# A change to a kernel

A Trainium2 kernel in raw Bass. Each change is traced through the code before it is run; then its result is given, and at the end why.

## The inputs

From the reference program:

~~~python
D_MODEL = 1024
BATCH = 1
SEQ = 512
DEPTH = 1
HG_HEADS = 8
HG_DK = 128
HG_DV = 128
HG_CHUNK = 64
RET_HEADS = 4
RET_DK = 256
RET_DV = 512
RET_CHUNK = 128
ROPE_BASE = 10000.0
PEER_HEADS = 8
PEER_NKEYS = 128
PEER_N_EXPERTS = PEER_NKEYS * PEER_NKEYS
PEER_QDIM = 256
PEER_HALF = PEER_QDIM // 2
PEER_TOPK = 16
PEER_BLOCK = 128
NORM_EPS = 1e-6
IN_SIZES = (HG_HEADS * HG_DK, HG_HEADS * HG_DK, HG_HEADS * HG_DV, HG_HEADS * HG_DV,
            RET_HEADS * RET_DK, RET_HEADS * RET_DK, RET_HEADS * RET_DV, RET_HEADS * RET_DV,
            D_MODEL, D_MODEL)
IN_WIDTH = (2 * HG_HEADS * HG_DK + 2 * HG_HEADS * HG_DV + 2 * RET_HEADS * RET_DK
            + 2 * RET_HEADS * RET_DV + 2 * D_MODEL)
CHUNK = 64
Q_BLOCK = 128
MIX = D_MODEL
W_LRU = MIX // 2
LRU_BLOCKS = 8
LRU_BW = W_LRU // LRU_BLOCKS
LRU_C = 8.0
CONV_A = 4
SB_HEADS = 4
SB_DH = MIX // 4 // SB_HEADS
SB_W = SB_HEADS * SB_DH
DF_HEADS = 4
DF_DV = MIX // 4 // DF_HEADS
DF_DQK = DF_DV // 2
CONV_FF = 3
def setup_inputs(seed=0):
    out = dict(first_inputs(seed))
    for name, value in second_inputs(seed + 1).items():
        if name != "x":
            out[name + "_2"] = value
    return out
def setup_inputs(seed=0):
    import zlib
    import numpy as np
    out = dict(_drawn_inputs(seed))
    spreads = {}
    factors = {'hg_norm_w': 3.133,
     'norm1_g_2': 3.236,
     'conv_a_b_2': 8.264,
     'b_rgate_2': 35.489,
     'b_igate_2': 33.208,
     'lam_k1_2': 8.0,
     'subln_g_2': 28.252,
     'norm2_g_2': 11.278,
     'conv_ff_b_2': 23.251,
     'final_g_2': 22.973}
    for name, (base, spread) in spreads.items():
        noise = np.random.default_rng([zlib.crc32(name.encode()), seed]).standard_normal(out[name].shape)
        drawn = base * np.exp(spread * noise) if base else spread * noise
        out[name] = __import__('jax').numpy.asarray(drawn.astype(out[name].dtype))
    for name, factor in factors.items():
        out[name] = (out[name] * factor).astype(out[name].dtype)
    return out
~~~

## The kernel

This version passes the check below. Parts that the changes do not touch are left out, as marked.

~~~python
import numpy as np
import concourse.bass as bass
from concourse import mybir
F32 = mybir.dt.float32
F32R = mybir.dt.float32r
U32 = mybir.dt.uint32
ACT = mybir.ActivationFunctionType
ALU = mybir.AluOpType
AX = mybir.AxisListType
P = 128
D = 1024
T = 512
KT = D // P
TT = T // P
EPS = 1e-6
HG_HEADS, HG_DK = 8, 128
# ... lines 17 to 30 left out
LEVELS = [0, 64, 32, 16, 8, 4, 2, 1]
# ... lines 32 to 52 left out
class Count:
    def __init__(self, eng, passed):
        self.eng, self.passed, self.base, self.loops = eng, passed, {}, []
    def alone(self):
        if self.loops:
            self.eng.sem_inc(self.passed, 1)
    def due(self, sem, n=1, back=0):
        self.base[sem.name] = self.base.get(sem.name, 0) + n
        value = least = self.base[sem.name] - back
        for reg, deltas, first in self.loops:
            step = deltas.get(sem.name, 0)
            if step:
                value = value + reg * step
                least += step * first
        assert least >= 0 or isinstance(value, int), sem.name
        return max(value, 0) if isinstance(value, int) else value
    def once(self, body, *args):
        before = dict(self.base)
        body(*args)
        self.delta = {s: v - before.get(s, 0) for s, v in self.base.items() if v != before.get(s, 0)}
    def loop(self, first, end, body):
        start, delta = dict(self.base), self.delta
        self.alone()
        self.base = {s: v - first * delta.get(s, 0) for s, v in start.items()}
        with self.eng.Fori(first, end) as i:
            self.loops.append((i, delta, first))
            body(i)
            self.loops.pop()
        self.base = {s: v + (end - first) * delta.get(s, 0) for s, v in start.items()}
    def repeat(self, n, body):
        self.once(body, 0)
        if n > 1:
            self.loop(1, n, body)
def build(nc, x, weights, vectors, tables, keys, lru_gates, out):
    top = nc.sbuf_base + (-nc.sbuf_base) % 64
    limit = nc.sbuf_usable_end
    def place(name, shape, at, dtype=F32):
        size = int(np.prod(shape[1:])) * 4
        assert top + at + size <= limit, (name, top + at + size, limit)
        return nc.alloc_sbuf_tensor_at(name, shape, dtype, offset=top + at)
    KB = 1024
    w_raw = place("w_raw", [P, RAW, 1024], 0)
    w_hi = place("w_hi", [P, 2, 1024], 16 * KB, F32R)
    w_lo = place("w_lo", [P, 2, 1024], 24 * KB, F32R)
    h_hi = place("h_hi", [P, KT, T], 32 * KB, F32R)
    h_lo = place("h_lo", [P, KT, T], 48 * KB, F32R)
    X0 = 64 * KB
    resid = place("resid", [P, KT, T], X0)
# ... lines 101 to 109 left out
    tab = place("tab", [P, TAB["cos"][0]], TAB0)
    A0 = TAB0 + 4 * TAB["cos"][0]
    A0 += -A0 % 32
    def v(name, i=0, n=1):
        return vec[:, VEC[name][0] + i:VEC[name][0] + i + n]
    def t_(name):
        return tab[:, TAB[name][0]:TAB[name][0] + TAB[name][1]]
    hq_ = place("hg_q_then_o", [P, HG_HEADS, T], A0)
    rq = place("ret_q", [P, 8, T], A0 + 16 * KB)
    rk = place("ret_k", [P, 8, T], A0 + 32 * KB)
    hb = place("hg_log_decay", [P, HG_HEADS, T], A0 + 48 * KB)
    hk = place("hg_k", [P, HG_HEADS, T], A0 + 64 * KB)
# ... lines 122 to 131 stand in the diff
    skip = place("skip", [P, 1], W0 + 27 * KB)
    scan_keep = place("scan_keep", [P, T], W0 + 16 * KB)
    far_e = place("far_e", [P, 3, 128], W0 + 28 * KB)
    lev_e, lev_z = tmp, sq
    rv = place("ret_v_then_o", [P, TT, RET_HEADS * RET_DV], A0 + 48 * KB)
    rot_q = place("rot_q", [P, 2, T], W0)
    rot_k = place("rot_k", [P, 2, T], W0 + 4 * KB)
    ratt = place("ret_att", [P, TT * 512], W0 + 8 * KB)
    cos_sin = place("cos_sin", [P, 2, T], W0 + 16 * KB)
    rtmp = place("ret_tmp", [P, 2, T], W0 + 20 * KB)
    rvh = place("ret_head_v", [P, TT, RET_DV], X0)
    decay = place("decay", [P, RET_HEADS, T], X0 + 8 * KB)
    oh_hi = place("o_hg_hi", [P, 8, T], W0, F32R)
# ... lines 145 to 147 left out
    or_hi = place("o_ret_hi", [P, 16, T], W0, F32R)
# ... lines 149 to 158 left out
    top_u = place("top_u", [P, 16, TOPK], S1 + KB, U32)
    top_f = place("top_f", [P, 16, TOPK], S1 + 2 * KB)
    best_s = place("best_s", [P, PEER_HEADS, TOPK], S1 + 3 * KB)
    best_u = place("best_u", [P, CHOICES], S1 + 3 * KB + 512, U32)
    row_u = place("row_u", [P, 2, CHOICES], S1 + KB, U32)
# ... lines 164 to 193 left out
    bank = [nc.alloc_psum_tensor(f"bank{n}", [P, T], F32) for n in range(8)]
# ... lines 195 to 205 left out
    hi_split, split_done, hot_gated = (sem(n) for n in (
        "hi_split", "split_done", "hot_gated"))
    tile_done, pair_used, sq_used, lev_done, far_done, o_done = (sem(n) for n in (
        "tile_done", "pair_used", "sq_used", "lev_done", "far_done", "o_done"))
# ... lines 210 to 213 left out
    acc_read_act, acc_read_dve, tok_read = (sem(n) for n in (
        "acc_read_act", "acc_read_dve", "tok_read"))
    act_step, sq_done, root_done, bounds_exp, logf_done, head_ready = (sem(n) for n in (
        "act_step", "sq_done", "root_done", "bounds_exp", "logf_done", "head_ready"))
    far_q_exp, lev_exp, att_far, o_read, rvh_ready, ret_o_read = (sem(n) for n in (
# ... lines 219 to 225 left out
    dve_step, eps_set, ones_set, h_ready, bounds_shifted, f_done = (sem(n) for n in (
        "dve_step", "eps_set", "ones_set", "h_ready", "bounds_shifted", "f_done"))
    decay_done, far_e_ready, lev_diff, far_ready, lev_ready, lev_read = (sem(n) for n in (
# ... lines 229 to 249 left out
    def one(t, i):
        return t[:, bass.ds(i, 1), :].rearrange("p a n -> p (a n)")
# ... lines 252 to 256 left out
    def _(sp):
# ... lines 258 to 309 left out
        sp.wait_ge(final_done, c.due(final_done, KT))
# ... lines 311 to 313 left out
    def _(pool):
# ... lines 315 to 317 left out
        def split(slot):
            pair = slot % 2
            pool.wait_ge(raw_loaded[slot], c.due(raw_loaded[slot], 16))
            pool.wait_ge(tile_done, c.due(tile_done, 1, back=2))
            nc.gpsimd.tensor_tensor(w_hi[:, pair, :], w_raw[:, slot, :], one_col.to_broadcast((P, 1024)), ALU.mult).then_inc(hi_split, 1)
            pool.wait_ge(hi_split, c.due(hi_split))
            nc.gpsimd.tensor_tensor(w_lo[:, pair, :], w_raw[:, slot, :], f32(w_hi[:, pair, :]), ALU.subtract).then_inc(split_done, 1)
            pool.wait_ge(split_done, c.due(split_done))
# ... lines 326 to 347 left out
    def _(pe):
        c = Count(pe, pe_passed)
        mm = nc.tensor.matmul
        def settle():
            pe.wait_ge(acc_read_act, c.due(acc_read_act, 0))
            pe.wait_ge(acc_read_dve, c.due(acc_read_dve, 0))
            pe.wait_ge(tok_read, c.due(tok_read, 0))
        def three(out_, hi, lo, rhs_hi, rhs_lo, first, last):
            mm(out_, hi, rhs_hi, start=first, stop=False)
            mm(out_, hi, rhs_lo, start=False, stop=False)
            return mm(out_, lo, rhs_hi, start=False, stop=last)
        def tile_fm(p, rhs_hi, rhs_lo, acc, first=True, last=True):
            pe.wait_ge(split_done, c.due(split_done))
            for k in range(KT):
                col = slice(k * P, (k + 1) * P)
                ins = three(acc, w_hi[:, p, col], w_lo[:, p, col], rhs_hi[:, k, :], rhs_lo[:, k, :],
                            first and k == 0, last and k == KT - 1)
            ins.then_inc(tile_done, 1)
        def tiles_fm(n, rhs_hi, rhs_lo, read):
            def two(i):
                for p in range(2):
                    pe.wait_ge(read, c.due(read, 1, back=2))
                    tile_fm(p, rhs_hi, rhs_lo, bank[p][:])
# ... lines 371 to 374 left out
        def dense_tm(groups):
            settle()
            def group(g):
                pe.wait_ge(tok_read, c.due(tok_read, TT, back=TT))
                for j in range(4):
                    pe.wait_ge(split_done, c.due(split_done))
                    for k2 in range(2):
                        k = 2 * j + k2
                        col = slice(k2 * 512, k2 * 512 + 512)
                        for tt in range(TT):
                            tok = slice(tt * P, tt * P + P)
                            o = bank[2 + tt][:]
                            mm(o, h_hi[:, k, tok], w_hi[:, j % 2, col], start=k == 0, stop=False)
                            mm(o, h_hi[:, k, tok], w_lo[:, j % 2, col], start=False, stop=False)
                            ins = mm(o, h_lo[:, k, tok], w_hi[:, j % 2, col], start=False, stop=k == KT - 1)
                    ins.then_inc(tile_done, 1)
            c.repeat(groups, group)
        def norm():
            for k in range(KT):
                pe.wait_ge(sq_done, c.due(sq_done))
                mm(bank[7][:], ones[:], sq[:, k % 2, :], start=k == 0, stop=k == KT - 1).then_inc(sq_used, 1)
        pe.wait_ge(ones_set, c.due(ones_set))
        norm()
        pe.wait_ge(h_ready, c.due(h_ready, KT))
# ... lines 399 to 433 stand in the diff
            pe.wait_ge(rot_ready, c.due(rot_ready))
            for j in range(TT):
                pe.wait_ge(ret_att, c.due(ret_att, 1, back=2))
                for k in range(2):
                    ins = mm(bank[2 + j % 2][:, 0:T - j * P], rot_k[:, k, j * P:j * P + P], rot_q[:, k, j * P:T],
                             start=k == 0, stop=k == 1)
                ins.then_inc(ret_s_done, 1)
            pe.wait_ge(ret_att, c.due(ret_att, 0))
            pe.wait_ge(rvh_ready, c.due(rvh_ready))
            for m in range(4):
                pe.wait_ge(ret_o_read, c.due(ret_o_read, 1, back=2))
                for j in range(TT):
                    ins = mm(bank[4 + m % 2][:, j * P:T], rvh[:, j, m * P:m * P + P], ratt[:, j * 512:j * 512 + T - j * P],
                             start=j == 0, stop=j == TT - 1)
                ins.then_inc(ret_o_done, 1)
        c.repeat(RET_HEADS, ret_head)
        pe.wait_ge(ret_o_read, c.due(ret_o_read, 0))
        def hg_norm(i):
            for p in range(2):
                pe.wait_ge(sq_done, c.due(sq_done))
                mm(bank[2 + p][:], ones[:], sq[:, p, :], start=True, stop=True).then_inc(sq_used, 1)
        c.repeat(HG_HEADS // 2, hg_norm)
        def ret_norm(i):
            for m in range(4):
                pe.wait_ge(sq_done, c.due(sq_done))
                mm(bank[4][:], ones[:], sq[:, m % 2, :], start=m == 0, stop=m == 3).then_inc(sq_used, 1)
        c.repeat(RET_HEADS, ret_norm)
        dense_fm(8, h_hi, h_lo, acc_read_act)
        dense_fm(8, h_hi, h_lo, acc_read_act)
        pe.wait_ge(gated, c.due(gated, 8))
        dense_fm(8, oh_hi, oh_lo, acc_read_dve)
        dense_fm(8, h_hi, h_lo, acc_read_act)
        dense_fm(16, h_hi, h_lo, acc_read_act)
        pe.wait_ge(gated, c.due(gated, 16))
        settle()
        def two_deep(i):
            for n in range(2):
                pe.wait_ge(acc_read_dve, c.due(acc_read_dve, 1, back=2))
                tile_fm(0, or_hi[:, 0:8, :], or_lo[0], bank[n][:], last=False)
                tile_fm(1, or_hi[:, 8:16, :], or_lo[1], bank[n][:], first=False)
        c.repeat(4, two_deep)
        pe.wait_ge(h_ready, c.due(h_ready, KT))
        dense_fm(8, h_hi, h_lo, acc_read_dve)
        norm()
        pe.wait_ge(h_ready, c.due(h_ready, KT))
        dense_fm(16, h_hi, h_lo, acc_read_act)
        settle()
        pe.wait_ge(keys_in, c.due(keys_in, 16))
        for tt in range(TT):
            pe.wait_ge(score_read, c.due(score_read, 4, back=4))
            for n in range(16):
                ins = mm(bank[2 + n // 4][:, n % 4 * P:n % 4 * P + P], peer_q[:, n, tt * P:tt * P + P], sub_keys[:, n, :],
                         start=n % 4 == 0, stop=n % 4 == 3)
            ins.then_inc(score_done, 1)
        pe.wait_ge(score_read, c.due(score_read, 0))
        def turn():
            pe.wait_ge(chosen_done, c.due(chosen_done))
            for n in range(3):
                ins = nc.tensor.transpose(bank[6][:, n * P:n * P + P], chosen[:, n, :], t_("identity"))
            ins.then_inc(turned, 1)
        def gate_lot():
            def two(i):
                for p in range(2):
                    pe.wait_ge(hot_gated, c.due(hot_gated))
                    pe.wait_ge(gate_read, c.due(gate_read, 2, back=4))
                    for t in range(TOKENS_PER_BATCH):
                        ins = mm(bank[2 + 2 * p + t // 4][:, t % 4 * P:t % 4 * P + P], hot2[:, p, t, :], hot1[:, p, t, :],
                                 start=t % 4 == 0, stop=t % 4 == 3)
                    ins.then_inc(batch_done, 1)
# ... lines 503 to 511 left out
        def expert_values():
            for half in range(2):
                banks = [bank[(2 + half * 4 + m) % 8] for m in range(4)]
                pe.wait_ge(x_added, c.due(x_added, 4, back=8))
                pe.wait_ge(acc_read_act, c.due(acc_read_act, 0))
                def values(i, first, last):
                    for p in range(2):
                        pe.wait_ge(split_done, c.due(split_done))
                        for e in range(2):
                            pe.wait_ge(ew_ready, c.due(ew_ready))
                            for m in range(4):
                                col = slice(e * 512 + m * P, e * 512 + m * P + P)
                                ins = three(banks[m][:], w_hi[:, p, col], w_lo[:, p, col], ew_hi[:, e, :], ew_lo[:, e, :],
# ... lines 525 to 561 left out
        def sb_tails(h):
            pe.wait_ge(sb_sp_ready, c.due(sb_sp_ready, TT))
            for j in range(TT):
                pe.wait_ge(sb_tail_read, c.due(sb_tail_read, 1, back=2))
                acc = bank[j % 2]
                for j2 in range(j, TT):
                    ins = mm(acc[:, (j2 - j) * P:T - j * P], t_("later") if j2 == j else ones[:], sbw[:, j2, 0:T - j2 * P],
                             start=j2 == j, stop=j2 == TT - 1)
                ins.then_inc(sb_tail_done, 1)
        def sb_out(h):
# ... lines 572 to 574 left out
            for j in range(TT):
                ins = mm(bank[6][head_row(h), j * P:T], val2[:, j, h * 64:h * 64 + 64], sbw[:, j, 0:T - j * P],
# ... lines 577 to 584 left out
        def df_turn(h, i):
            pe.wait_ge(df_p_ready, c.due(df_p_ready))
            pe.wait_ge(df_pt_read, c.due(df_pt_read, 1, back=1))
            for j in range(i + 1):
                ins = nc.tensor.transpose(bank[4][:, j * P:j * P + P], dfp[:, j * P:j * P + P], t_("identity"))
            ins.then_inc(df_pt_done, 1)
        def df_out(h):
# ... lines 592 to 594 left out
            for j in range(TT):
                ins = mm(bank[7][head_row(h), j * P:T], val2[:, j, 256 + h * 64:256 + h * 64 + 64], dfpt[:, j, j * P:T],
                         start=j == 0, stop=j == TT - 1)
            ins.then_inc(df_o_done, 1)
        def df_squares(pair):
            pe.wait_ge(sq_done, c.due(sq_done))
            mm(bank[5][:], t_("halves"), sq[:, pair, :], start=True, stop=True).then_inc(sq_used, 1)
# ... lines 602 to 620 left out
        pe.wait_ge(h_ready, c.due(h_ready, KT))
# ... lines 622 to 624 left out
        def down(i, first, last):
            for p in range(2):
                pe.wait_ge(split_done, c.due(split_done))
                for n in range(KT):
                    col = slice(n * P, n * P + P)
                    ins = three(bank[n][:], w_hi[:, p, col], w_lo[:, p, col], one(ff_hi, i * 2 + p), one(ff_lo, i * 2 + p),
                                first and p == 0, last and p == 1)
                ins.then_inc(tile_done, 1)
        n = FF_TILES // 2
        c.once(down, 0, True, False)
        c.loop(1, n - 1, lambda i: down(i, False, False))
        c.once(down, n - 1, False, True)
        pe.wait_ge(down_read, c.due(down_read, KT))
        norm()
    @block.scalar
    def _(act):
        c = Count(act, act_passed)
        fn = nc.scalar.activation
        def fn_at(*args, **kw):
            c.alone()
            return fn(*args, **kw)
        def evac(n, where, func=ACT.Copy, scale=1.0, first=0):
            def two(i):
                for p in range(2):
                    act.wait_ge(tile_done, c.due(tile_done))
                    fn_at(one(where, i * 2 + (first + p)), bank[p][:], func, scale=scale).then_inc(acc_read_act, 1)
            c.repeat(n // 2, two)
        def evac_tm(groups, where):
            def group(g):
                act.wait_ge(tile_done, c.due(tile_done, 4))
                for tt in range(TT):
                    fn_at(where[:, tt, bass.ds(g * 512, 512)], bank[2 + tt][:], ACT.Copy).then_inc(tok_read, 1)
                    act.wait_ge(tok_read, c.due(tok_read))
            c.repeat(groups, group)
        def norm(src, width=D):
            for k in range(KT):
                act.wait_ge(sq_used, c.due(sq_used, 1, back=2))
                fn(sq[:, k % 2, :], src[:, k, :], ACT.Square).then_inc(sq_done, 1)
                act.wait_ge(sq_done, c.due(sq_done))
            act.wait_ge(sq_used, c.due(sq_used, 0))
            fn(rstd[:], bank[7][:], ACT.Sqrt, scale=1.0 / D, bias=eps[:]).then_inc(root_done, 1)
            act.wait_ge(root_done, c.due(root_done))
        act.wait_ge(x_in, c.due(x_in, 16))
        act.wait_ge(eps_set, c.due(eps_set))
        norm(resid)
        act.wait_ge(bounds_shifted, c.due(bounds_shifted))
        fn(tiny[:, 0:16], tiny[:, 0:16], ACT.Exp).then_inc(bounds_exp, 1)
        act.wait_ge(bounds_exp, c.due(bounds_exp))
        evac(8, hk, ACT.Sigmoid)
        evac(8, hq_, ACT.Copy, HG_DK ** -0.5)
        evac_tm(2, hv)
        act.wait_ge(f_done, c.due(f_done))
# ... lines 677 to 727 stand in the diff
        def ret_head(i):
            fn_at(rvh[:], rv[:, :, bass.ds(i * RET_DV, RET_DV)], ACT.Copy).then_inc(rvh_ready, 1)
            act.wait_ge(rvh_ready, c.due(rvh_ready))
            for m in range(4):
                act.wait_ge(ret_o_done, c.due(ret_o_done))
                fn_at(rv[:, m, bass.ds(i * RET_DV, T)], bank[4 + m % 2][:], ACT.Copy).then_inc(ret_o_read, 1)
                act.wait_ge(ret_o_read, c.due(ret_o_read))
        c.repeat(RET_HEADS, ret_head)
        def hg_norm(i):
            for p in range(2):
                fn_at(sq[:, p, :], one(hq_, i * 2 + p), ACT.Square).then_inc(sq_done, 1)
                act.wait_ge(sq_done, c.due(sq_done))
            for p in range(2):
                act.wait_ge(sq_used, c.due(sq_used))
                act.wait_ge(normed, c.due(normed, 1, back=2))
                fn(tmp[:, p, :], bank[2 + p][:], ACT.Sqrt, scale=1.0 / 128, bias=eps[:]).then_inc(root_done, 1)
                act.wait_ge(root_done, c.due(root_done))
        c.repeat(HG_HEADS // 2, hg_norm)
        def ret_norm(i):
            act.wait_ge(normed, c.due(normed, 0))
            for m in range(4):
                act.wait_ge(sq_used, c.due(sq_used, 1, back=2))
                fn_at(sq[:, m % 2, :], rv[:, m, bass.ds(i * RET_DV, T)], ACT.Square).then_inc(sq_done, 1)
                act.wait_ge(sq_done, c.due(sq_done))
            act.wait_ge(sq_used, c.due(sq_used, 0))
            fn(tmp[:, 0, :], bank[4][:], ACT.Sqrt, scale=1.0 / RET_DV, bias=eps[:]).then_inc(root_done, 1)
# ... lines 754 to 756 left out
        def silu(n):
            def two(i):
                for p in range(2):
                    act.wait_ge(tile_done, c.due(tile_done))
                    act.wait_ge(gated, c.due(gated, 1, back=2))
                    fn(sq[:, p, :], bank[p][:], ACT.Silu).then_inc(acc_read_act, 1)
                    act.wait_ge(acc_read_act, c.due(acc_read_act))
# ... lines 764 to 766 left out
        act.wait_ge(tile_done, c.due(tile_done, 8))
# ... lines 768 to 771 left out
        act.wait_ge(tile_done, c.due(tile_done, 16))
        act.dma_start(resid[:], x).then_inc(x_in, 16)
        act.wait_ge(tile_done, c.due(tile_done, 8))
# ... lines 775 to 777 left out
        for tt in range(TT):
            act.wait_ge(score_done, c.due(score_done))
            for n in range(4):
                fn(scores[:, tt, n * 4:n * 4 + 4, :].rearrange("p a n -> p (a n)"), bank[2 + n][:], ACT.Copy).then_inc(score_read, 1)
        def shares():
            act.wait_ge(best_shifted, c.due(best_shifted))
            fn(best_s[:], best_s[:], ACT.Exp).then_inc(best_exp, 1)
        def staged(lot):
            act.wait_ge(gates_out, c.due(gates_out, 16, back=16))
            def two(i):
                for p in range(2):
                    act.wait_ge(batch_done, c.due(batch_done))
                    for b in range(2):
                        t0 = i * (2 * TOKENS_PER_BATCH) + p * TOKENS_PER_BATCH + 4 * b
                        fn_at(stage[:, :, bass.ds(t0, 4)].rearrange("p k t -> p t k"),
                              bank[2 + 2 * p + b][:].rearrange("p (t k) -> p t k", k=NKEYS), ACT.Copy).then_inc(gate_read, 1)
# ... lines 794 to 808 left out
        def expert_values():
            for half in range(2):
                def values(i):
                    if half == 0:
                        act.wait_ge(weighted, c.due(weighted, 4))
                    for p in range(2):
                        for e in range(2):
                            if e == 0:
                                act.wait_ge(pair_used, c.due(pair_used, 1, back=1))
                            else:
                                act.wait_ge(tile_done, c.due(tile_done, 1, back=1))
# ... lines 820 to 887 left out
        def df_squares(pair):
            act.wait_ge(df_o_done, 2 * pair + 2)
            fn(dfo[:, pair, :], bank[7][:], ACT.Copy).then_inc(df_o_read, 1)
            act.wait_ge(df_o_read, c.due(df_o_read))
            fn(sq[:, pair, :], dfo[:, pair, :], ACT.Square).then_inc(sq_done, 1)
        def df_root():
            act.wait_ge(sq_used, c.due(sq_used))
            fn(rstd[:], bank[5][:], ACT.Sqrt, scale=1.0 / DF_DV, bias=eps[:]).then_inc(root_done, 1)
# ... lines 896 to 914 left out
        def ff(i):
            act.wait_ge(acc_read_dve, c.due(acc_read_dve, 2))
            act.wait_ge(ff_ready, c.due(ff_ready, 1, back=1))
            fn(act_g[:, 0, :], conv[:, 0, :], ACT.Silu).then_inc(ff_silu, 1)
            act.wait_ge(ff_silu, c.due(ff_silu))
        c.repeat(FF_TILES, ff)
        act.wait_ge(down_read, c.due(down_read, KT))
        norm(resid)
    @block.vector
    def _(dve):
        c = Count(dve, dve_passed)
        ve = nc.vector
        tt_ = ve.tensor_tensor
        ts = ve.tensor_scalar
        stt = ve.scalar_tensor_tensor
        def pair(hi, lo, value, done):
            ve.tensor_copy(hi, value).then_inc(dve_step, 1)
            dve.wait_ge(dve_step, c.due(dve_step))
            tt_(lo, value, f32(hi), ALU.subtract).then_inc(done, 1)
            dve.wait_ge(done, c.due(done))
        def inverse_root():
            dve.wait_ge(root_done, c.due(root_done))
            ve.reciprocal(rstd[:], rstd[:]).then_inc(dve_step, 1)
            dve.wait_ge(dve_step, c.due(dve_step))
        def normed_pair(gain):
            inverse_root()
            for k in range(KT):
                stt(tmp[:, k % 2, :], resid[:, k, :], v(gain, k), rstd[:], ALU.mult, ALU.mult).then_inc(dve_step, 1)
                dve.wait_ge(dve_step, c.due(dve_step))
                pair(h_hi[:, k, :], h_lo[:, k, :], tmp[:, k % 2, :], h_ready)
        ve.memset(eps[:], EPS).then_inc(eps_set, 1)
        dve.wait_ge(eps_set, c.due(eps_set))
        ve.memset(ones[:], 1.0).then_inc(ones_set, 1)
# ... lines 948 to 952 left out
        tt_(tiny[:, 0:8], b0, tiny[:, 16:24], ALU.subtract).then_inc(dve_step, 1)
        dve.wait_ge(dve_step, c.due(dve_step))
        tt_(tiny[:, 8:16], b1, tiny[:, 16:24], ALU.subtract).then_inc(bounds_shifted, 1)
# ... lines 956 to 961 left out
        ve.reciprocal(tiny[:, 16:24], tiny[:, 16:24]).then_inc(dve_step, 1)
# ... lines 963 to 967 left out
        dve.wait_ge(acc_read_act, c.due(acc_read_act, 8))
        for h in range(HG_HEADS):
            ts(hb[:, h, :], hk[:, h, :], tiny[:, 32 + h:33 + h], tiny[:, 24 + h:25 + h], ALU.mult, ALU.add).then_inc(dve_step, 1)
            dve.wait_ge(dve_step, c.due(dve_step))
        ts(hk[:], hb[:], -1.0, 1.0, ALU.mult, ALU.add).then_inc(f_done, 1)
        dve.wait_ge(f_done, c.due(f_done))
        dve.wait_ge(logf_done, c.due(logf_done))
        dve.wait_ge(masks_in, c.due(masks_in, 32))
        def scan(h):
            ve.tensor_tensor_scan(one(hb, h), scan_keep[:], one(hb, h), 0.0, ALU.mult, ALU.add).then_inc(decay_done, 1)
            dve.wait_ge(decay_done, c.due(decay_done))
# ... lines 979 to 1042 stand in the diff
            cos, sin = cos_sin[:, 0, :], cos_sin[:, 1, :]
            for n, (src, dst) in enumerate(((rq, rot_q), (rk, rot_k))):
                x1, x2 = one(src, i * 2), one(src, i * 2 + 1)
                for m, (f1, f2, op) in enumerate(((cos, sin, ALU.subtract), (sin, cos, ALU.add))):
                    tt_(rtmp[:, 0, :], x1, f1, ALU.mult).then_inc(dve_step, 1)
                    dve.wait_ge(dve_step, c.due(dve_step))
                    tt_(rtmp[:, 1, :], x2, f2, ALU.mult).then_inc(dve_step, 1)
                    dve.wait_ge(dve_step, c.due(dve_step))
                    done = rot_ready if n == m == 1 else dve_step
                    tt_(dst[:, m, :], rtmp[:, 0, :], rtmp[:, 1, :], op).then_inc(done, 1)
                    dve.wait_ge(done, c.due(done))
            dve.wait_ge(ret_o_done, c.due(ret_o_done, 4, back=4))
            for j in range(TT):
                N = T - j * P
                dve.wait_ge(ret_s_done, c.due(ret_s_done))
                tt_(ratt[:, j * 512:j * 512 + N], bank[2 + j % 2][:, 0:N], decay[:, bass.ds(i, 1), 0:N].rearrange("p a n -> p (a n)"),
# ... lines 1059 to 1061 left out
        def hg_norm(i):
            for p in range(2):
                n = i * 2 + p
                dve.wait_ge(root_done, c.due(root_done))
                ve.reciprocal(tmp[:, p, :], tmp[:, p, :]).then_inc(dve_step, 1)
                dve.wait_ge(dve_step, c.due(dve_step))
                gain = vec[:, bass.ds(n + VEC["hg_norm"][0], 1)]
                stt(one(hq_, n), one(hq_, n), gain, tmp[:, p, :], ALU.mult, ALU.mult).then_inc(normed, 1)
                dve.wait_ge(normed, c.due(normed))
        c.repeat(HG_HEADS // 2, hg_norm)
        def ret_norm(i):
            dve.wait_ge(root_done, c.due(root_done))
            ve.reciprocal(tmp[:, 0, :], tmp[:, 0, :]).then_inc(dve_step, 1)
            dve.wait_ge(dve_step, c.due(dve_step))
            for m in range(4):
                o = rv[:, m, bass.ds(i * RET_DV, T)]
                done = normed if m == 3 else dve_step
                tt_(o, o, tmp[:, 0, :], ALU.mult).then_inc(done, 1)
                dve.wait_ge(done, c.due(done))
        c.repeat(RET_HEADS, ret_norm)
        c.base[acc_read_act.name] = ACT_READ["hg"]
        def hg_gate(i):
            for p in range(2):
                n = i * 2 + p
                dve.wait_ge(acc_read_act, c.due(acc_read_act))
                tt_(tmp[:, p, :], one(hq_, n), sq[:, p, :], ALU.mult).then_inc(dve_step, 1)
                dve.wait_ge(dve_step, c.due(dve_step))
                pair(one(oh_hi, n), one(oh_lo, n), tmp[:, p, :], gated)
        c.repeat(4, hg_gate)
        dve.wait_ge(acc_read_act, c.due(acc_read_act, 8))
        c.base[tile_done.name] = START["w_hg"]
        def branch_hg(i):
            for p in range(2):
                dve.wait_ge(tile_done, c.due(tile_done))
# ... lines 1096 to 1099 left out
        dve.wait_ge(acc_read_act, c.due(acc_read_act, 8))
        for half in range(2):
            def ret_gate(i):
                for m in range(4):
                    dve.wait_ge(acc_read_act, c.due(acc_read_act))
# ... lines 1105 to 1110 left out
        def merge(i):
            for p in range(2):
                n = i * 2 + p
                dve.wait_ge(tile_done, c.due(tile_done, 2))
                tt_(one(gb, n), one(gb, n), bank[p][:], ALU.mult).then_inc(acc_read_dve, 1)
                dve.wait_ge(acc_read_dve, c.due(acc_read_dve))
                tt_(tmp[:, p, :], one(ga, n), one(gb, n), ALU.add).then_inc(dve_step, 1)
# ... lines 1118 to 1121 left out
        def to_residual(n):
            def two(i):
                for p in range(2):
                    dve.wait_ge(tile_done, c.due(tile_done))
# ... lines 1126 to 1419 left out
        def ff(i):
            for p in range(2):
# ... lines 1422 to 1425 left out
                acc, y = bank[p], conv[:, p, :]
# ... lines 1427 to 1448 left out
def tables_of_shapes():
# ... lines 1450 to 1471 left out
    masks = np.zeros((P, len(LEVELS), P), f)
# ... lines 1473 to 1517 left out
        np.broadcast_to(lam_qk, (P, 128))], axis=1)
# ... lines 1519 to 1539 left out
~~~

## The check

Each version is built for the chip and then run in the instruction-level simulator with its race detector on. The run must end, and the outputs must be finite and agree with the reference within bounds. A version can fail by a data race, a semaphore race, a deadlock, NaN or inf, wrong values, a read of memory that it has not written, or a refusal by the build. The simulator fills memory that was never written with NaN and refuses most reads of bytes that still belong to an earlier tile. The race detector takes semaphore waits and drains, with what follows from them, as order. Queue order serves between TensorE's matmuls and transposes, except in the row-tile case below; on another engine it does not order a compute instruction's write after an earlier compute instruction's read, whatever the distance. It also counts as data races, when nothing orders them, two engines on one PSUM bank and 32-partition quadrant, reads included; two matmuls from different row tiles of one tiling mode into one bank and quadrant; and two Pool instructions in which different Q7 cores both read or both write the same 16 partitions, the cores being counted from each operand's start partition. A wait on an engine's compute instruction covers its earlier compute instructions. Most reads of SBUF or PSUM bytes last written under another tensor's name are refused, padding included.

## Change 1, to the kernel above

~~~diff
--- before.py
+++ after.py
@@ -122,10 +122,8 @@
     hv = place("hg_v", [P, TT, HG_HEADS * 128], X0)
     W0 = A0 + 80 * KB
     att = place("hg_att", [P, TT * 640], W0)
-    head_b = place("head_b", [P, T], W0 + 10 * KB)
-    head_k = place("head_k", [P, T], W0 + 12 * KB)
-    head_q = place("head_q", [P, T], W0 + 14 * KB)
-    head_v = place("head_v", [P, TT, 128], W0 + 16 * KB)
+    head_k = [place(f"head_k{p}", [P, T], W0 + (10 + 2 * p) * KB) for p in range(2)]
+    head_v = [place(f"head_v{p}", [P, TT, 128], W0 + (14 + 2 * p) * KB) for p in range(2)]
     far_k = place("far_k", [P, 3, 128], W0 + 18 * KB)
     far_q = place("far_q", [P, 768], W0 + 20 * KB)
     masks = place("masks", [P, len(LEVELS), P], W0 + 23 * KB)
@@ -399,35 +397,44 @@
         dense_fm(16, h_hi, h_lo, acc_read_act)
         dense_tm(2)
         settle()
-        def hgrn_head(i):
-            pe.wait_ge(head_ready, c.due(head_ready))
+        def tile_part(p, acc, part):
+            if part == 0:
+                pe.wait_ge(acc_read_act, c.due(acc_read_act, 1, back=2))
+                pe.wait_ge(split_done, c.due(split_done))
+            for k in (2 * part, 2 * part + 1):
+                col = slice(k * P, (k + 1) * P)
+                ins = three(acc, w_hi[:, p, col], w_lo[:, p, col], h_hi[:, k, :], h_lo[:, k, :], k == 0, k == KT - 1)
+            if part == 3:
+                ins.then_inc(tile_done, 1)
+        def hgrn_head(i, p):
             def level(lhs, rhs, l):
                 pe.wait_ge(lev_read, c.due(lev_read, 1, back=2))
                 for j in range(TT):
                     tok = slice(j * P, j * P + P)
                     ins = mm(bank[2 + l % 2][:, tok], lhs[:, tok], rhs[:, tok], start=j == 0, stop=j == TT - 1)
                 ins.then_inc(lev_done, 1)
-            level(head_k, head_q, 0)
-            pe.wait_ge(acc_read_act, c.due(acc_read_act, 1, back=2))
-            tile_fm(0, h_hi, h_lo, bank[0][:])
+            pe.wait_ge(head_ready, c.due(head_ready, 2))
+            level(head_k[p], one(hq_, i), 0)
             pe.wait_ge(far_ready, c.due(far_ready))
             pe.wait_ge(att_far, c.due(att_far, 3, back=3))
             mm(bank[4][:, 0:384], far_k[:, 0, :], far_q[:, 0:384], start=True, stop=True)
             mm(bank[5][:, 0:256], far_k[:, 1, :], far_q[:, 384:640], start=True, stop=False)
             mm(bank[5][:, 256:384], far_k[:, 2, :], far_q[:, 640:768], start=False, stop=True).then_inc(far_done, 1)
+            tile_part(0, bank[0][:], 0)
             for l in range(1, len(LEVELS)):
-                pe.wait_ge(lev_ready, c.due(lev_ready))
+                pe.wait_ge(lev_ready, c.due(lev_ready, 2))
                 level(lev_z[:, l % 2, :], lev_z[:, l % 2, :], l)
-                if l == 3:
-                    pe.wait_ge(acc_read_act, c.due(acc_read_act, 1, back=2))
-                    tile_fm(1, h_hi, h_lo, bank[1][:])
+                tile_part(l // 4, bank[l // 4][:], l % 4)
             pe.wait_ge(lev_read, c.due(lev_read, 0))
             pe.wait_ge(att_far, c.due(att_far, 0))
             pe.wait_ge(o_read, c.due(o_read, 1, back=1))
             for j in range(TT):
-                ins = mm(bank[6][:, j * P:T], head_v[:, j, :], att[:, j * 640:j * 640 + T - j * P], start=j == 0, stop=j == TT - 1)
+                ins = mm(bank[6][:, j * P:T], head_v[p][:, j, :], att[:, j * 640:j * 640 + T - j * P], start=j == 0, stop=j == TT - 1)
             ins.then_inc(o_done, 1)
-        c.repeat(HG_HEADS, hgrn_head)
+        def hgrn_heads(i):
+            for p in range(2):
+                hgrn_head(i * 2 + p, p)
+        c.repeat(HG_HEADS // 2, hgrn_heads)
         dense_tm(4)
         settle()
         def ret_head(i):
@@ -677,51 +684,46 @@
         fn(hb[:], hb[:], ACT.Ln).then_inc(logf_done, 1)
         act.wait_ge(logf_done, c.due(logf_done))
         act.wait_ge(decay_done, c.due(decay_done, HG_HEADS))
-        def hgrn_head(i):
-            act.wait_ge(o_done, c.due(o_done, 1, back=1))
-            fn_at(head_b[:], one(hb, i), ACT.Copy).then_inc(act_step, 1)
-            act.wait_ge(act_step, c.due(act_step))
-            fn_at(head_k[:], one(hk, i), ACT.Copy).then_inc(act_step, 1)
-            act.wait_ge(act_step, c.due(act_step))
-            fn_at(head_q[:], one(hq_, i), ACT.Copy).then_inc(act_step, 1)
-            act.wait_ge(act_step, c.due(act_step))
-            fn_at(head_v[:], hv[:, :, bass.ds(i * 128, 128)], ACT.Copy).then_inc(head_ready, 1)
-            act.wait_ge(head_ready, c.due(head_ready))
-            act.wait_ge(far_e_ready, c.due(far_e_ready))
-            fn(far_e[:], far_e[:], ACT.Exp).then_inc(act_step, 1)
-            act.wait_ge(act_step, c.due(act_step))
-            tile = [head_b[:, j * P:j * P + P] for j in range(TT)]
-            total = [head_b[:, j * P + P - 1:j * P + P] for j in range(TT)]
+        def head_copies(i, p):
+            fn_at(head_k[p][:], one(hk, i), ACT.Copy).then_inc(head_ready, 1)
+            fn_at(head_v[p][:], hv[:, :, bass.ds(i * 128, 128)], ACT.Copy).then_inc(head_ready, 1)
+        def far_decays(i):
+            act.wait_ge(far_e_ready, c.due(far_e_ready, 2))
+            fn(far_e[:], far_e[:], ACT.Exp).then_inc(far_q_exp, 1)
+            b = one(hb, i)
+            tile = [b[:, j * P:j * P + P] for j in range(TT)]
+            total = [b[:, j * P + P - 1:j * P + P] for j in range(TT)]
             for n, (j, bias) in enumerate(((1, None), (2, total[1]), (3, skip[:]), (2, None), (3, total[2]), (3, None))):
                 extra = {} if bias is None else {"bias": bias}
-                done = far_q_exp if n == 5 else act_step
-                fn(far_q[:, n * P:n * P + P], tile[j], ACT.Exp, **extra).then_inc(done, 1)
-                act.wait_ge(done, c.due(done))
-            def products():
-                act.wait_ge(far_done, c.due(far_done))
-                fn(att[:, 128:512], bank[4][:, 0:384], ACT.Copy).then_inc(att_far, 1)
-                act.wait_ge(att_far, c.due(att_far))
-                fn(att[:, 768:1024], bank[5][:, 0:256], ACT.Copy).then_inc(att_far, 1)
-                act.wait_ge(att_far, c.due(att_far))
-                fn(att[:, 1408:1536], bank[5][:, 256:384], ACT.Copy).then_inc(att_far, 1)
-                act.wait_ge(att_far, c.due(att_far))
+                fn_at(far_q[:, n * P:n * P + P], tile[j], ACT.Exp, **extra).then_inc(far_q_exp, 1)
+        def hgrn_head(i, p, last=False):
             for l in range(1, len(LEVELS)):
-                act.wait_ge(lev_diff, c.due(lev_diff))
+                act.wait_ge(lev_diff, c.due(lev_diff, 2))
                 fn(lev_e[:, l % 2, :], lev_e[:, l % 2, :], ACT.Exp).then_inc(lev_exp, 1)
-                act.wait_ge(lev_exp, c.due(lev_exp))
                 if l == 2:
+                    act.wait_ge(far_done, c.due(far_done))
+                    fn(att[:, 128:512], bank[4][:, 0:384], ACT.Copy).then_inc(att_far, 1)
+                    fn(att[:, 768:1024], bank[5][:, 0:256], ACT.Copy).then_inc(att_far, 1)
+                    fn(att[:, 1408:1536], bank[5][:, 256:384], ACT.Copy).then_inc(att_far, 1)
+                if l == 4 and not last:
+                    head_copies(i + 1, 1 - p)
+                if l == 6:
                     act.wait_ge(tile_done, c.due(tile_done))
                     fn_at(one(rq, i), bank[0][:], ACT.Copy).then_inc(acc_read_act, 1)
-                    act.wait_ge(acc_read_act, c.due(acc_read_act))
-                if l == 4:
-                    products()
+            if not last:
+                far_decays(i + 1)
             act.wait_ge(tile_done, c.due(tile_done))
             fn_at(one(rk, i), bank[1][:], ACT.Copy, scale=RET_DK ** -0.5).then_inc(acc_read_act, 1)
-            act.wait_ge(acc_read_act, c.due(acc_read_act))
-            act.wait_ge(o_done, c.due(o_done, 0))
+            act.wait_ge(o_done, c.due(o_done))
             fn_at(one(hq_, i), bank[6][:], ACT.Copy).then_inc(o_read, 1)
-            act.wait_ge(o_read, c.due(o_read))
-        c.repeat(HG_HEADS, hgrn_head)
+        def hgrn_heads(i, last=False):
+            hgrn_head(i * 2, 0)
+            hgrn_head(i * 2 + 1, 1, last)
+        head_copies(0, 0)
+        far_decays(0)
+        c.once(hgrn_heads, 0)
+        c.loop(1, HG_HEADS // 2 - 1, hgrn_heads)
+        c.once(hgrn_heads, HG_HEADS // 2 - 1, True)
         act.dma_start(cos_sin[:], tables[:, TAB["cos"][0]:TAB["cos"][0] + 1024].rearrange("p (a n) -> p a n", a=2)).then_inc(cs_in, 16)
         act.dma_start(decay[:], tables[:, TAB["decay"][0]:TAB["decay"][0] + RET_HEADS * T].rearrange("p (a n) -> p a n", a=RET_HEADS)).then_inc(cs_in, 16)
         evac_tm(4, rv)
@@ -979,64 +981,70 @@
         c.repeat(HG_HEADS, scan)
         ve.memset(att[:], 0.0).then_inc(dve_step, 1)
         dve.wait_ge(dve_step, c.due(dve_step))
-        def hgrn_head(i):
-            dve.wait_ge(head_ready, c.due(head_ready))
-            tiles = head_b[:].rearrange("p (j n) -> p j n", n=P)
-            tt_(far_e[:], tiles[:, 0:3, P - 1:P].to_broadcast((P, 3, P)), tiles[:, 0:3, :], ALU.subtract).then_inc(dve_step, 1)
-            dve.wait_ge(dve_step, c.due(dve_step))
+        def halves(t, w):
+            both = t.rearrange("p (b n) -> p b n", n=2 * w)
+            return both[:, :, 0:w], both[:, :, w:2 * w]
+        def diff(i, l):
+            w = LEVELS[l]
+            left, right = halves(one(hb, i), w)
+            e_left, e_right = halves(lev_e[:, l % 2, :], w)
+            last = left[:, :, w - 1:w].to_broadcast((P, T // (2 * w), w))
+            tt_(e_right, right, last, ALU.subtract).then_inc(lev_diff, 1)
+            tt_(e_left, last, left, ALU.subtract).then_inc(lev_diff, 1)
+        def scaled(i, l, p):
+            w = LEVELS[l]
+            dve.wait_ge(lev_exp, c.due(lev_exp))
+            e_left, e_right = halves(lev_e[:, l % 2, :], w)
+            z_left, z_right = halves(lev_z[:, l % 2, :], w)
+            tt_(z_right, halves(one(hq_, i), w)[1], e_right, ALU.mult).then_inc(lev_ready, 1)
+            tt_(z_left, halves(head_k[p][:], w)[0], e_left, ALU.mult).then_inc(lev_ready, 1)
+        def select(l):
+            dve.wait_ge(lev_done, c.due(lev_done))
+            c.alone()
+            ve.copy_predicated(att[:].rearrange("p (j n) -> p j n", n=640)[:, :, 0:P],
+                               masks[:, l, :].bitcast(U32).unsqueeze(1).to_broadcast((P, TT, P)),
+                               bank[2 + l % 2][:].rearrange("p (j n) -> p j n", n=P)).then_inc(lev_read, 1)
+            dve.wait_ge(lev_read, c.due(lev_read))
+        def far_start(i):
+            tiles = one(hb, i).rearrange("p (j n) -> p j n", n=P)
+            tt_(far_e[:], tiles[:, 0:3, P - 1:P].to_broadcast((P, 3, P)), tiles[:, 0:3, :], ALU.subtract).then_inc(far_e_ready, 1)
             tt_(skip[:], tiles[:, 1, P - 1:P], tiles[:, 2, P - 1:P], ALU.add).then_inc(far_e_ready, 1)
-            dve.wait_ge(far_e_ready, c.due(far_e_ready))
-            def halves(t, w):
-                both = t.rearrange("p (b n) -> p b n", n=2 * w)
-                return both[:, :, 0:w], both[:, :, w:2 * w]
-            def diff(l):
-                w = LEVELS[l]
-                left, right = halves(head_b[:], w)
-                e_left, e_right = halves(lev_e[:, l % 2, :], w)
-                last = left[:, :, w - 1:w].to_broadcast((P, T // (2 * w), w))
-                tt_(e_right, right, last, ALU.subtract).then_inc(dve_step, 1)
-                dve.wait_ge(dve_step, c.due(dve_step))
-                tt_(e_left, last, left, ALU.subtract).then_inc(lev_diff, 1)
-                dve.wait_ge(lev_diff, c.due(lev_diff))
-            def scaled(l):
-                w = LEVELS[l]
-                dve.wait_ge(lev_exp, c.due(lev_exp))
-                e_left, e_right = halves(lev_e[:, l % 2, :], w)
-                z_left, z_right = halves(lev_z[:, l % 2, :], w)
-                tt_(z_right, halves(head_q[:], w)[1], e_right, ALU.mult).then_inc(dve_step, 1)
-                dve.wait_ge(dve_step, c.due(dve_step))
-                tt_(z_left, halves(head_k[:], w)[0], e_left, ALU.mult).then_inc(lev_ready, 1)
-                dve.wait_ge(lev_ready, c.due(lev_ready))
-            def select(l):
-                c.alone()
-                ve.copy_predicated(att[:].rearrange("p (j n) -> p j n", n=640)[:, :, 0:P],
-                                   masks[:, l, :].bitcast(U32).unsqueeze(1).to_broadcast((P, TT, P)),
-                                   bank[2 + l % 2][:].rearrange("p (j n) -> p j n", n=P)).then_inc(lev_read, 1)
-                dve.wait_ge(lev_read, c.due(lev_read))
-            diff(1)
-            diff(2)
-            dve.wait_ge(far_q_exp, c.due(far_q_exp))
-            tt_(far_k[:], head_k[:, 0:384].rearrange("p (j n) -> p j n", n=P), far_e[:], ALU.mult).then_inc(dve_step, 1)
-            dve.wait_ge(dve_step, c.due(dve_step))
-            tt_(far_q[:, 0:384], far_q[:, 0:384], head_q[:, 128:512], ALU.mult).then_inc(dve_step, 1)
-            dve.wait_ge(dve_step, c.due(dve_step))
-            tt_(far_q[:, 384:640], far_q[:, 384:640], head_q[:, 256:512], ALU.mult).then_inc(dve_step, 1)
-            dve.wait_ge(dve_step, c.due(dve_step))
-            tt_(far_q[:, 640:768], far_q[:, 640:768], head_q[:, 384:512], ALU.mult).then_inc(far_ready, 1)
-            dve.wait_ge(far_ready, c.due(far_ready))
+            diff(i, 1)
+            diff(i, 2)
+        def far_scaled(i, p):
+            dve.wait_ge(head_ready, c.due(head_ready, 2))
+            dve.wait_ge(far_q_exp, c.due(far_q_exp, 7))
+            q = one(hq_, i)
+            tt_(far_k[:], head_k[p][:, 0:384].rearrange("p (j n) -> p j n", n=P), far_e[:], ALU.mult).then_inc(dve_step, 1)
+            tt_(far_q[:, 0:384], far_q[:, 0:384], q[:, 128:512], ALU.mult).then_inc(dve_step, 1)
+            tt_(far_q[:, 384:640], far_q[:, 384:640], q[:, 256:512], ALU.mult).then_inc(dve_step, 1)
+            tt_(far_q[:, 640:768], far_q[:, 640:768], q[:, 384:512], ALU.mult).then_inc(far_ready, 1)
+            dve.wait_ge(dve_step, c.due(dve_step, 3))
+        def hgrn_head(i, p, last=False):
+            top = len(LEVELS) - 1
+            scaled(i, 1, p)
             dve.wait_ge(o_done, c.due(o_done, 1, back=1))
-            dve.wait_ge(lev_done, c.due(lev_done))
             select(0)
-            scaled(1)
-            for l in range(2, len(LEVELS)):
-                scaled(l)
-                dve.wait_ge(lev_done, c.due(lev_done))
+            for l in range(2, top + 1):
+                scaled(i, l, p)
+                if l < top:
+                    dve.wait_ge(lev_ready, c.due(lev_ready, 2 if l > 2 else 4) - 2)
+                    diff(i, l + 1)
                 select(l - 1)
-                if l + 1 < len(LEVELS):
-                    diff(l + 1)
-            dve.wait_ge(lev_done, c.due(lev_done))
-            select(len(LEVELS) - 1)
-        c.repeat(HG_HEADS, hgrn_head)
+            dve.wait_ge(lev_ready, c.due(lev_ready, 4))
+            if not last:
+                far_start(i + 1)
+            select(top)
+            if not last:
+                far_scaled(i + 1, 1 - p)
+        def hgrn_heads(i, last=False):
+            hgrn_head(i * 2, 0)
+            hgrn_head(i * 2 + 1, 1, last)
+        far_start(0)
+        far_scaled(0, 0)
+        c.once(hgrn_heads, 0)
+        c.loop(1, HG_HEADS // 2 - 1, hgrn_heads)
+        c.once(hgrn_heads, HG_HEADS // 2 - 1, True)
         dve.wait_ge(cs_in, c.due(cs_in, 32))
         def ret_head(i):
             dve.wait_ge(ret_s_done, c.due(ret_s_done, 0))
~~~

### Trace

Step 1. Hunks in diff order, with P=128, T=512, LEVELS of 8 entries.
- Placement: `head_b`, `head_q` are gone. `head_k[0/1]` stand at W0+10, +12 KB and `head_v[0/1]` at W0+14, +16 KB.
- PE: `tile_part` cuts each 8-k tile into four parts. `hgrn_head(i, p)` reads `hq_` and `head_k[p]`, with waits of 2 on `head_ready` and `lev_ready`. Heads go in pairs.
- ACT: `head_copies` and `far_decays` run one head ahead. Many self waits are removed, and `far_q_exp` now counts 7.
- DVE: `lev_diff`, `lev_ready` and `far_e_ready` count 2 per use. `far_start` and `far_scaled` run ahead, and there are two new `lev_ready` waits. Both ACT and DVE use once, loop, once.

Step 2. Placement. `att` is 2560*4 = 10240 bytes, W0 to W0+10 KB. Each head tile is 2 KB: k0 10-12, k1 12-14, v0 14-16, v1 16-18. `far_k` starts at 18. No overlap inside the phase. `scan_keep` also holds 16-18 KB. Can head 1's value copy land on it while a scan reads? ACT waits `act.wait_ge(decay_done, c.due(decay_done, HG_HEADS))`, which follows all scans, so no.

Step 3. PE tile parts. Part 0 of bank 0 follows the far products. For l=1,2,3, `l // 4` is 0 and `l % 4` is 1,2,3. For l=4..7 it is bank 1, parts 0..3. The k pairs are 0-1, 2-3, 4-5, 6-7, so start is at k=0 and stop at k=7. Two `tile_done` per head, two waits on `split_done`: the totals match the removed code. The other matmuls between parts write banks 2, 3, 4, 5 and 6, so no foreign start flag clears the group's bits in bank 0 or 1.

Step 4. `head_ready`. ACT raises it twice per head. PE takes `due(head_ready, 2)` and DVE takes 2 in `far_scaled`. Does `head_copies(i + 1, 1 - p)` overwrite data still read by head i-1? ACT passed `act.wait_ge(o_done, c.due(o_done))` at the end of head i-1. PE's `o_done` follows its reads of `head_v` and its waits for every `lev_ready`, which cover DVE's reads of `head_k`. That is ordered.

Step 5. Far path. `far_start` writes `far_e` and `skip` (2 increments), ACT waits 2, then issues 1 + 6 = 7 increments, and DVE waits 7. The exponentials write disjoint parts of `far_q`. PE's reads of the old `far_q` are before `far_done`, which ACT awaits at l == 2. PE's reads of `far_k` precede level 1's `lev_done`, which DVE awaits in `select(1)`. DVE's own read of `far_e` is closed by `dve.wait_ge(dve_step, c.due(dve_step, 3))`.

Step 6. Writing `one(hq_, i)` from bank 6. DVE's reads of it precede `lev_ready` and `far_ready`, PE's precede `o_done`, and ACT waits `o_done`. Ordered.

Step 7. Level buffers. `diff(i, l + 1)` rewrites the half of `lev_e` that `scaled(l - 1)` read, on the same engine, so a wait is needed. Head 0, all values from base 0:
- l=1: `scaled` issues increments 1, 2.
- l=2: `scaled` issues 3, 4. `due(lev_ready, 4)` makes base 4, and 4 - 2 = 2: level 1 is complete. Correct.
- l=3: increments reach 6, base 6, wait 4.
- l=4: increments 8, base 8, wait 6.
- l=5: increments 10, base 10, wait 8.
- l=6: increments 12, base 12, wait 10. `diff(7)` is safe.
- l=7: increments reach 14. `if l < top` is false, so base stays 12.

`lev_z[:, l % 2]` is rewritten only after `select(l - 2)` waited for `lev_done` of level l-2, so it is safe against PE.

Step 8. After that loop comes `dve.wait_ge(lev_ready, c.due(lev_ready, 4))`. Base goes 12 + 4 = 16, and the wait value is 16. How many increments exist by then? `scaled` is called for l=1 and l=2..7, seven calls of two: 14. Could the 4 be meant for levels 6 and 7 together? The wait at l=6 subtracts 2 from the returned value, but `due` has already stored `self.base[sem.name] = ... + n`, so level 6 is already counted. The step from base 12 should bring 2 more.

Step 9. Can anything else raise `lev_ready`? In the printed code only the two lines of `scaled` carry `.then_inc(lev_ready, 1)`. PE only waits on it, 2 for each of 7 levels, or 14 per head, which agrees with 14 increments and contradicts 16. The next `scaled` belongs to head 1 and sits behind this wait on the same queue. The omitted lines hold other phases; DVE cannot reach its own later ones while blocked.

Step 10. Who then stops. DVE stands at `lev_ready >= 16` with the semaphore at 14. It has not issued `far_start(1)` or `select(7)`. PE finishes level 7, then `pe.wait_ge(lev_read, c.due(lev_read, 0))` wants 8 in head 0, while `select(0)` to `select(6)` gave 7. ACT finishes l=7, then `far_decays(1)` waits for `far_e_ready` 4 with 2 present. Pool waits for further `tile_done`. No queue frees DVE.

Step 11. Does anything fail before that point in head 0? The first `far_start(0)` reads `hb` after scans that each waited on `decay_done`. ACT's three copies write `att` columns 128:512, 768:1024 and 1408:1536, disjoint from the predicated columns 0:128, 640:768, 1280:1408 and 1920:2048. The memset of `att` was awaited before `far_scaled`, and `far_ready` leads to `far_done`, so it is before these copies. Banks 2 and 3 alternate, with PE holding `due(lev_read, 1, back=2)`. ACT's reads of banks 4 and 5 are before the next far matmuls by `att_far`, 3 per head. No race is found there.

Step 12. Build side. `due` asserts only that `least` is not negative, and 16 passes. The loop's delta for `lev_ready` on DVE would be 32 per pair against 28 real increments, widening the gap later, but head 0 already stops. The new tensor_tensor forms keep the removed code's operand kinds, in SBUF.

Step 13. Weighing. The data order of the one-head-ahead scheme holds wherever traced. The count does not: the `lev_ready` wait at the end of DVE's `hgrn_head` asks for 16 where 14 increments can exist, on every schedule and already in the first head. The forecast is a deadlock.

Verdict before the run: it deadlocks (chance of passing: 3 in 100).

### Result

The version deadlocked.

~~~text
DeadlockException: Deadlock detected!
simulate(): machine quiescent with 25 timeline(s) still parked — deadlock:
  core 0 I-10785: parked on SemWait { wait: SyncWait { sync_type: semaphore, id: 184, ant_name: Some("lev_ready"), wait_mode: sem_ge_imm, wait_value: Some(16), wait_reg: None }, receive_overhead_ns: 7 }
  core 0 I-15009: parked on SemWait { wait: SyncWait { sync_type: semaphore, id: 123, ant_name: Some("split_done"), wait_mode: sem_ge_reg, wait_value: None, wait_reg: Some("SP_tmp_165") }, receive_overhead_ns: 0 }
  core 0 I-2032: parked on SemWait { wait: SyncWait { sync_type: semaphore, id: 185, ant_name: Some("lev_read"), wait_mode: sem_ge_imm, wait_value: Some(8), wait_reg: None }, receive_overhead_ns: 12 }
  core 0 I-8118: parked on SemWait { wait: SyncWait { sync_type: semaphore, id: 181, ant_name: Some("far_e_ready"), wait_mode: sem_ge_imm, wait_value: Some(4), wait_reg: None }, receive_overhead_ns: 8 }
[cut]
~~~

## Trying a fix

Steps 8 to 10 found it: the message's `lev_ready` wait of 16 is DVE's tail wait, against 14 increments; PE's `lev_read` 8 and ACT's `far_e_ready` 4 follow from it. Level 6 is already in the base of 12, so the tail must add 2.

~~~diff
--- before.py
+++ after.py
@@ -1032,5 +1032,5 @@
                     diff(i, l + 1)
                 select(l - 1)
-            dve.wait_ge(lev_ready, c.due(lev_ready, 4))
+            dve.wait_ge(lev_ready, c.due(lev_ready, 2))
             if not last:
                 far_start(i + 1)
~~~

The tail now waits for 14, which the seven calls of `scaled` supply, and still covers the reads of both `lev_e` halves before `far_start` rewrites them. The count per pair becomes 28, matching PE, so the loop and the last pair stay in step. The remaining risk is a fault the stop in head 0 hid: reuse of the head copies or the handover to the retention phase. Both trace as ordered through `o_done`, so a pass is likely. Chance of passing: 88 in 100.

The patched version passed the check.

The pass confirms that a tail wait of 14 more per head can be met in all four pairs, and no hidden second fault showed; the patched version was not run on a chip. The patch cures the fault and gives up no overlap or line of the change's scheme. Mending the wait inside the loop would do as well: `c.due(lev_ready, 2)` there, without the lag, gives the same 2 to 10 and leaves 4 for the tail.

## Why change 1 failed

The rule comes from the code of `Count.due`: it stores the full n in the base, and both `back` and a subtraction outside the call lower only the value waited for. Before the change, the DVE waited for `lev_ready` right after each single increment, so nothing lagged.

A chip would hang too (not run): the Trainium skill's page on debugging hangs names unsatisfiable semaphore waits as a cause.

The trace in hindsight. The trace's forecast was right and for the real cause. Step 8 decided it, on the base that step 7 supplied by seeing that l=7 skips `due`; step 9 checked that PE's count per head agrees with the real increments. The waits that step 10 predicted for DVE, PE and ACT stand in the message; Pool's does not show in the printed part. Step 12 misreads the assert of `due`, which also lets any `int` value through, as every value of head 0 is; that 16 passes holds all the same. The result settles that no left-out line raises `lev_ready` in time. The patched version's pass supports the closures in steps 2 to 6 and 11 under the checker.

To carry over. When a wait is made to lag, as `due(...) - 2` or through `back`, tally the stored base apart from the value waited for, including trips that skip the call, and compare the last wait with the increments that can come before it.
